# A change to a kernel

A Trainium2 kernel in raw Bass. Each change is traced through the code before it is run; then its result is given, and at the end why.

## The inputs

From the reference program:

~~~python
D_MODEL = 1024
BATCH = 1
SEQ = 512
DEPTH = 1
HEAD_DIM = 64
ATTN_HEADS = 8
ATTN_WIDTH = ATTN_HEADS * HEAD_DIM
ROPE_DIM = HEAD_DIM // 4
ROPE_THETA = 500000.0
DILATED_PATTERNS = ((128, 1), (512, 4), (2048, 16))
HG_HEADS = 4
HG_EXPAND = 128
HG_VDIM = 128
HG_KDIM = HG_HEADS * HG_EXPAND
HG_WIDTH = HG_HEADS * HG_VDIM
HG_CHUNK = 64
MIX_WIDTH = ATTN_WIDTH + HG_WIDTH
IN_SIZES = (ATTN_WIDTH, ATTN_WIDTH, ATTN_WIDTH, HG_KDIM, HG_KDIM, HG_WIDTH, HG_WIDTH)
IN_COLS = sum(IN_SIZES)
D_FF = 2816
EPS = 1e-6
NEG_INF = -1e30
DEPTH_2 = 2
N_HEADS = 8
N_KV = 2
HPG = N_HEADS // N_KV
ATTN_W = N_HEADS * HEAD_DIM
KV_W = N_KV * HEAD_DIM
CONV_CH = D_MODEL - ATTN_W
CONV_W = 3
D_MIX = ATTN_W + CONV_CH
CMP_BLOCK = 32
CMP_STRIDE = 16
CMP_HIDDEN = 256
SEL_BLOCK = 64
SEL_TOPN = 16
WINDOW = 512
WIN_QBLOCK = 128
SEL_QCHUNK = 64
N_EXPERTS = 8
TOP_K = 2
D_FF_EXPERT = 1408
N_DENSE = (DEPTH_2 + 1) // 2
N_MOE = DEPTH_2 // 2
ALPHA = (2 * DEPTH_2) ** 0.25
LN_EPS = 1e-5
def setup_inputs(seed=0):
    out = dict(first_inputs(seed))
    for name, value in second_inputs(seed + 1).items():
        if name != "x":
            out[name + "_2"] = value
    return out
def setup_inputs(seed=0):
    import zlib
    import numpy as np
    out = dict(_drawn_inputs(seed))
    spreads = {}
    factors = {'ffn1_norm': 3.188,
     'q_norm': 8.0,
     'k_norm': 8.0,
     'hg_out_norm': 4.497,
     'ffn2_norm': 5.525,
     'cmp_pos_2': 5.023,
     'cmp_b1_2': 8.0,
     'cmp_b2_2': 8.0}
    for name, (base, spread) in spreads.items():
        noise = np.random.default_rng([zlib.crc32(name.encode()), seed]).standard_normal(out[name].shape)
        drawn = base * np.exp(spread * noise) if base else spread * noise
        out[name] = jnp.asarray(drawn.astype(out[name].dtype))
    for name, factor in factors.items():
        out[name] = (out[name] * factor).astype(out[name].dtype)
    return out
~~~

## The kernel

This version passes the check below. Parts that the changes do not touch are left out, as marked.

~~~python
from contextlib import ExitStack
import numpy as np
import concourse.bass as bass
from concourse import mybir
F32 = mybir.dt.float32
F32R = mybir.dt.float32r
I32 = mybir.dt.int32
U32 = mybir.dt.uint32
ALU = mybir.AluOpType
ACT = mybir.ActivationFunctionType
AX = mybir.AxisListType
P = 128
S = 512
NT = S // P
D = 1024
KD = D // P
FF = 2816 // P
FF_PARTS = (12, 10)
HD = 64
HEADS = 8
SCALE = float(HD) ** -0.5
# ... lines 22 to 29 left out
NE = 8
FE = 1408 // P
CAP = 160
WIDE = 256
TAIL = CAP - P
# ... lines 35 to 44 left out
UPS = 12
NI = UPS + 6
RAWS, SPLITS = 6, 3
# ... lines 48 to 54 left out
    at, col = 0, {}
# ... lines 56 to 94 left out
def build(nc, t, out, stop="all"):
    sizes, first = stream_plan(stop)
    full = stop == "all"
    with ExitStack() as ctx:
# ... lines 99 to 120 left out
        with ExitStack() as mid:
# ... lines 122 to 147 left out
            with ExitStack() as mid2:
# ... lines 149 to 161 left out
                vcz = sb("vcz", [P, 2, 4, HD], on=mid2)
# ... lines 163 to 171 left out
        with ExitStack() as moe:
            gg_hi = sb("gg_hi", [P, FE, P], F32R, on=moe)
            gg_lo = sb("gg_lo", [P, FE, P], F32R, on=moe)
            hm = sb("hm", [P, FE, P], on=moe)
            xtok = sb("xtok", [P, NT, D], on=moe)
            raw_m = sb("raw_m", [P, RAWS, 2 * D], on=moe)
            wmh = sb("wmh", [P, SPLITS, 2 * D], F32R, on=moe)
            wml = sb("wml", [P, SPLITS, 2 * D], F32R, on=moe)
            lastrow = sb("lastrow", [P, 2 * D], on=moe)
            xrow = sb("xrow", [P, D], on=moe)
            xrow_t = sb("xrow_t", [TAIL, D], on=moe)
            xg_hi = sb("xg_hi", [P, KD, P], F32R, on=moe)
            xg_lo = sb("xg_lo", [P, KD, P], F32R, on=moe)
            xg_tail = sb("xg_tail", [P, KD, TAIL], on=moe)
            sil = sb("sil", [P, 2, 256], on=moe)
            sil_tail = sb("sil_tail", [P, 2, HD], on=moe)
            hm_tail = sb("hm_tail", [P, 3, P], on=moe)
            gg_tail = sb("gg_tail", [P, 3, P], on=moe)
            y_rows = sb("y_rows", [P, D], on=moe)
# ... lines 191 to 212 left out
        ps = ctx.enter_context(nc.psum_tensor("ps", [P, 8, S], F32))
# ... lines 214 to 242 left out
        split_base, at = {}, 0
# ... lines 244 to 283 left out
        def spread(c, g, i):
            return slice(g * HD, g * HD + HD), 4 + 2 * (c % 2), slice(i * P, (i + 1) * P), slice(0, (i + 1) * P)
        def recurrent(buf, h):
            return buf[:, h // 2, ITEM + (h % 2) * S:ITEM + (h % 2 + 1) * S]
        def pe_block1_mixer(pe):
# ... lines 289 to 412 left out
            def product(d):
# ... lines 414 to 422 left out
                for j in range(i + 2):
                    tiles = 2 if j <= i else 1
                    for g in range(2):
                        h = 2 * c + g
                        mm = nc.tensor.matmul(ps[g * HD:(g + 1) * HD, 6 + c % 2, (i + 2 - tiles) * P:(i + 2) * P],
                                              vtok[:, h // 4, j, (h % 4) * HD:(h % 4 + 1) * HD],
# ... lines 429 to 768 left out
        def pe_mixer(pe, l):
# ... lines 770 to 811 left out
            for g in range(2):
                for hh in range(2):
                    mm = nc.tensor.matmul(ps[0:NCMP, KEYS + 1, g * HD:(g + 1) * HD], hid[:, 1, hh, g * NCMP:(g + 1) * NCMP],
# ... lines 815 to 818 left out
            for i in range(NT):
                for c in range(4):
                    for part, src in enumerate((qh, ql)):
                        for g in range(2):
                            rows, at = slice(g * HD, g * HD + HD), (i % 2) * 256 + c * 2 * NPAD
# ... lines 824 to 826 left out
            def scores(s):
# ... lines 828 to 833 left out
                for product in range(3):
                    for g in range(2):
                        rows = slice(g * HD, g * HD + HD)
# ... lines 837 to 860 left out
            def product(d):
# ... lines 862 to 868 left out
                for j in range(i + 1):
                    for g in range(2):
                        mm = nc.tensor.matmul(ps[g * HD:(g + 1) * HD, 6 + t % 2, c * P:(c + 2) * P],
                                              vgate[:, j, 128 * b + g * HD:128 * b + (g + 1) * HD],
# ... lines 873 to 875 left out
                if d % 4 == 3:
                    pe.wait_ge(c_copied, t0 + t + 1)
                    for c in range(4):
                        for g in range(2):
                            mm = nc.tensor.matmul(ps[g * HD:(g + 1) * HD, 6 + t % 2, c * P:(c + 1) * P], vcz[:, g, c],
# ... lines 881 to 980 left out
        def dve_mixer(dve, chain, l):
# ... lines 982 to 985 left out
            for j in range(4):
                n = na + j
                ahead(dve_split, n, n % 2, n // 2, ITEM, j, 4)
                if j == 0:
# ... lines 990 to 992 left out
                    for kv in range(2):
# ... lines 994 to 996 left out
                        for g in range(2):
                            src = ps[g * HD:(g + 1) * HD, 4 * (n % 2) + kv].rearrange("p (m c r) -> p c m r", c=8, r=2)
                            for par in range(2):
                                rows = slice(par * HD, par * HD + HD)
                                for ch in range(2):
                                    ins = nc.vector.tensor_tensor(
                                        wnf[rows, 8 * ch:8 * ch + 8, g], src[:, :, ch:ch + NCMP, par],
                                        pos[rows, kv, 8 * ch:8 * ch + 8].unsqueeze(2).to_broadcast([HD, 8, NCMP]), ALU.add)
# ... lines 1005 to 1007 left out
                        if kv:
                            dve.sem_inc(evac_done, 1)
# ... lines 1010 to 1023 left out
            for j in range(4):
# ... lines 1025 to 1027 left out
                if j % 2 == 0:
                    dve.sem_inc(evac_done, 1)
# ... lines 1030 to 1039 left out
                dve.sem_inc(d_hidden, 1)
# ... lines 1041 to 1058 left out
            def conv_out(q):
# ... lines 1060 to 1067 left out
                dve.sem_inc(v_conv, 1)
            half_split(nb + 1, 0)
            dve.wait_ge(d_small, l + 1)
            for g in range(2):
                rows = slice(g * HD, g * HD + HD)
                nc.vector.tensor_scalar(kcf[rows, 0:NCMP], ps[rows, KEYS, g * NCMP:(g + 1) * NCMP], vec(f"cmp_b2k{l}")[rows], None,
                                        ALU.add).then_inc(d_chain, 1)
                for c in range(4):
                    ins = nc.vector.tensor_tensor(vcz[c * 32:c * 32 + NCMP, g, c], ps[0:NCMP, KEYS + 1, g * HD:(g + 1) * HD], b2v,
# ... lines 1077 to 1165 left out
            return cs[:, g].rearrange("p i c n -> p (i c n)")
        m_turned, m_rows, m_logits, m_logits_out, m_folded, m_pair, m_pair_exp, m_picked, m_ranks, m_list = (sem(n) for n in (
            "m_turned", "m_rows", "m_logits", "m_logits_out", "m_folded", "m_pair", "m_pair_exp", "m_picked", "m_ranks", "m_list"))
        tables3, rows_stored = sem("tables3"), sem("rows_stored")
        e_raw = [sem(f"e_raw{i}") for i in range(RAWS)]
        e_hi, e_lo, e_done, e_pick, e_index, e_gidx, e_gather, e_xturn, e_xhi, e_xlo, e_xtail = (sem(n) for n in (
            "e_hi", "e_lo", "e_done", "e_pick", "e_index", "e_gidx", "e_gather", "e_xturn", "e_xhi", "e_xlo", "e_xtail"))
        e_silu, e_glu, e_turn, e_ghi, e_gtail, e_glo, e_next, e_sidx, e_y_act, e_y_dve, e_scatter, e_stored = (sem(n) for n in (
            "e_silu", "e_glu", "e_turn", "e_ghi", "e_gtail", "e_glo", "e_next", "e_sidx", "e_y_act", "e_y_dve", "e_scatter", "e_stored"))
        e_cols, e_empty, e_wide, e_ready = sem("e_cols"), sem("e_empty"), sem("e_wide"), sem("e_ready")
        lastrow_loaded = sem("lastrow_loaded")
        y_loaded = [sem(f"y_loaded{i}") for i in range(NT)]
        f_stat, f_rstd, f_row = sem("f_stat"), sem("f_rstd"), sem("f_row")
        NP_AT = PLAN - 1
        at = 0
        tab = {}
        for name, width in MTAB:
            tab[name] = mtab[:, at:at + width]
            at += width
        iota, upper, ones, iota8, fold = (tab[n] for n in ("iota", "upper", "ones", "iota8", "fold"))
        router = tab["router"].rearrange("p (k e) -> p k e", e=32)
        rows_dram = nc.dram_tensor("token_rows", [S, D], F32, kind="Internal").ap()
        y_dram = nc.dram_tensor("expert_rows", [2 * S + CAP + 8, D], F32, kind="Internal").ap()
        y_quarters = y_dram.rearrange("r (g c) -> (r g) c", g=4)
        def up_size(grp):
            return 256 if grp < 4 else 192
        def ways(j):
            return 4 if j < 2 else 3
        def moe_size(n):
            n %= NI
            return 8 * up_size(n // 2) if n < UPS else D * min(2, FE - 2 * (n - UPS))
        def sp_moe(sp):
            def load(expert, n):
                src = t["moe"][bass.ds(expert * NI + n, 1) if not isinstance(expert, int) else slice(expert * NI + n, expert * NI + n + 1)]
                sp.dma_start(raw_m[:, n % RAWS, 0:moe_size(n)],
                             src.rearrange("o p c -> (o p) c")[:, 0:moe_size(n)]).then_inc(e_raw[n % RAWS], 16)
            sp.wait_ge(evac_done, len(sizes))
            for n in range(RAWS):
                load(0, n)
            sp.dma_start(lastrow[:], t["lastrow"].to_broadcast([P, 2 * D])).then_inc(lastrow_loaded, 16)
            for tt in range(NT):
                sp.wait_ge(m_rows, 2 * tt + 2)
                sp.dma_start(rows_dram[tt * P:(tt + 1) * P], xtok[:, tt]).then_inc(rows_stored, 16)
            for n in range(RAWS, NI):
                sp.wait_ge(e_done, n - RAWS + 1)
                load(0, n)
            sp.wait_ge(m_list, 1)
            passes = sp.value_load(plan[0:1, 0, NP_AT:NP_AT + 1], min_val=NE, max_val=NE + EXTRA)
            with sp.Fori(0, passes - 1) as q:
                expert = sp.value_load(plan[0:1, 1, bass.ds(q + 1, 1)], min_val=0, max_val=NE - 1)
                for n in range(NI):
                    sp.wait_ge(e_done, q * NI + (NI + n - RAWS + 1))
                    load(expert, n)
            last = sp.value_load(plan[0:1, 1, NP_AT:NP_AT + 1], min_val=NE - 1, max_val=NE + EXTRA - 1)
            for n in range(2):
                sp.wait_ge(e_done, last * NI + (NI + n - RAWS + 1))
                sp.sem_inc(e_raw[n], 16)
            sp.wait_ge(e_scatter, passes * 32)
            for tt in range(NT):
                for c in range(2):
                    sp.dma_start(raw_m[:, 2 + tt, c * D:(c + 1) * D],
                                 y_dram[c * S + tt * P:c * S + (tt + 1) * P]).then_inc(y_loaded[tt], 16)
            for tt in range(NT):
                sp.wait_ge(f_row, tt + 1)
                sp.dma_start(out[tt * P:(tt + 1) * P], xtok[:, tt]).then_inc(stored, 16)
            sp.wait_ge(stored, 16 * NT)
        def pool_moe(pool):
            pool.wait_ge(n_bias, KD)
            pool.dma_start(mtab[:], t["mtab"]).then_inc(tables3, 16)
            def gather():
                pool.indirect_dma_start(xrow[:], None, rows_dram, bass.IndirectOffsetOnAxis(ap=gidx[:, 0:1], axis=0)).then_inc(e_gather, 16)
                pool.indirect_dma_start(xrow_t[:], None, rows_dram,
                                        bass.IndirectOffsetOnAxis(ap=gidx[0:TAIL, 1:2], axis=0)).then_inc(e_gather, 16)
            pool.wait_ge(e_gidx, 1)
            pool.wait_ge(rows_stored, 16 * NT)
            gather()
            pool.wait_ge(m_list, 1)
            passes = pool.value_load(plan[0:1, 0, NP_AT:NP_AT + 1], min_val=NE, max_val=NE + EXTRA)
            with pool.Fori(0, passes) as p:
                pool.wait_ge(e_gidx, p + 2)
# ... lines 1246 to 1252 stand in the diff
                pool.indirect_dma_start(y_dram, bass.IndirectOffsetOnAxis(ap=sidx[:, 0:1], axis=0), y_rows[:], None).then_inc(e_scatter, 16)
                pool.indirect_dma_start(y_quarters, bass.IndirectOffsetOnAxis(ap=sidx[:, 1:2], axis=0), y_tail[:], None).then_inc(e_scatter, 16)
                pool.wait_ge(e_scatter, p * 32 + 32)
                pool.sem_inc(e_stored, 1)
        def pe_moe(pe):
            pe.wait_ge(tables3, 16)
            for k in range(KD):
                g = k % 4
                pe.wait_ge(n_bias, k + 1)
                mm = nc.tensor.matmul(ps[32 * g:32 * g + 32, 4], router[:, k], xT[:, k], start=(k < 4), stop=(k >= 4))
            mm.then_inc(m_logits, 1)
            def turn_rows(b):
                tt, kh = b // 2, b % 2
                if b >= 4:
                    pe.wait_ge(m_rows, b - 3)
                for kk in range(4):
                    mm = nc.tensor.transpose(ps[:, b % 4, kk * P:(kk + 1) * P], xT[:, 4 * kh + kk, tt * P:(tt + 1) * P], ident)
                mm.then_inc(m_turned, 1)
            for b in range(4):
                turn_rows(b)
            pe.wait_ge(m_logits_out, 1)
            for tt in range(NT):
                mm = nc.tensor.matmul(ps[:, 5, tt * NE:(tt + 1) * NE], logits_t[:, tt * P:(tt + 1) * P], fold, start=True, stop=True)
            mm.then_inc(m_folded, 1)
            for b in range(4, 8):
                turn_rows(b)
            pe.wait_ge(m_picked, 1)
            for tt in range(NT + 1):
                for s in range(tt + 1 if tt < NT else NT):
                    mm = nc.tensor.matmul(ps[:, 6, tt * NE:(tt + 1) * NE], upper if s == tt else ones, picked[:, s],
                                          start=(s == 0), stop=(s == min(tt, NT - 1)))
            mm.then_inc(m_ranks, 1)
            def index(p):
                pe.wait_ge(e_pick, p + 1)
                if not isinstance(p, int):
                    pe.wait_ge(e_gtail, p * 3 - 2)
                for part in range(2):
                    for tt in range(NT):
                        mm = nc.tensor.matmul(ps[:, 5, P + 4 * part:P + 4 * part + 4], pick[:, tt, part * P:(part + 1) * P],
                                              pcol[:, tt], start=(tt == 0), stop=(tt == NT - 1))
                mm.then_inc(e_index, 1)
            def turn_x(p, part):
                pe.wait_ge(e_gather, p * 32 + 32)
                for k in range(4):
                    mm = nc.tensor.transpose(ps[:, part, k * P:(k + 1) * P],
                                             xrow[:, (4 * part + k) * P:(4 * part + k + 1) * P], ident)
                if part:
                    for k in range(KD):
                        mm = nc.tensor.transpose(ps[:, 2, k * TAIL:(k + 1) * TAIL], xrow_t[:, k * P:(k + 1) * P],
                                                 ident[0:TAIL, 0:TAIL])
                mm.then_inc(e_xturn, 1)
            index(0)
            turn_x(0, 0)
            turn_x(0, 1)
# ... lines 1307 to 1330 stand in the diff
                    for k in range(4):
                        kk = 4 * half + k
                        cols = slice(2 * w * k, 2 * w * (k + 1))
                        dst = ps[:, grp % 2, 0:2 * w]
# ... lines 1335 to 1343 stand in the diff
                        pe.wait_ge(e_next, p + 2)
                    for g in range(ways(j)):
# ... lines 1346 to 1395 stand in the diff
                act.wait_ge(m_turned, b + 1)
                nc.scalar.copy(xtok[:, tt, kh * S:(kh + 1) * S], ps[:, b % 4]).then_inc(m_rows, 1)
            act.wait_ge(m_pair, 1)
            nc.scalar.activation(pair[:, 0], pair[:, 0], ACT.Exp).then_inc(m_pair_exp, 1)
            def split(p, n, ahead=0):
                act.wait_ge(e_raw[n % RAWS], ((p + ahead) * (NI // RAWS) + (n // RAWS + 1)) * 16)
                if not (isinstance(p, int) and n < SPLITS):
                    act.wait_ge(e_done, (p + ahead) * NI + (n - SPLITS + 1))
                cols = slice(0, moe_size(n))
                nc.scalar.copy(wmh[:, n % SPLITS, cols], raw_m[:, n % RAWS, cols]).then_inc(e_hi, 1)
            def x_hi_part(p, part):
                act.wait_ge(e_xturn, p * 2 + (part + 1))
                dst = xg_hi[:, 4 * part:4 * part + 4].rearrange("p k c -> p (k c)")
                nc.scalar.copy(dst, ps[:, part]).then_inc(e_xhi, 1)
                if part:
# ... lines 1411 to 1416 stand in the diff
            passes = act.value_load(plan[0:1, 0, NP_AT:NP_AT + 1], min_val=NE, max_val=NE + EXTRA)
            with act.Fori(0, passes) as p:
                def silu(grp):
                    w, rows = up_size(grp), 32 * ways(grp // 2)
                    act.wait_ge(e_done, p * NI + (2 * grp + 2))
                    nc.scalar.activation(sil[:, grp % 2, 0:w], ps[:, grp % 2, 0:w], ACT.Silu)
                    nc.scalar.activation(sil_tail[0:rows, grp % 2], ps[0:rows, 2 + grp % 2, 0:HD],
                                         ACT.Silu).then_inc(e_silu, 1)
                def hidden(j):
                    act.wait_ge(e_turn, p * 3 + (j + 1))
                    n = ways(j)
                    nc.scalar.copy(gg_hi[:, 4 * j:4 * j + n].rearrange("p k c -> p (k c)"), ps[:, 4, 0:n * P]).then_inc(e_ghi, 1)
                    nc.scalar.copy(gg_tail[:, j, 0:32 * n], ps[:, 5, 0:32 * n]).then_inc(e_gtail, 1)
                for n in range(NI):
                    if n % 2 == 0 and 2 <= n <= UPS:
                        silu(n // 2 - 1)
                    if n in (6, 10, 14):
                        hidden((n - 6) // 4)
                    if n == 14:
                        x_hi_part(p + 1, 0)
                    if n == 16:
                        x_hi_part(p + 1, 1)
                    if n + 2 < NI:
                        split(p, n + 2)
                    else:
                        split(p, n + 2 - NI, 1)
                act.wait_ge(e_done, p * NI + NI)
                act.wait_ge(e_sidx, p + 1)
                nc.scalar.activation(y_rows[:, 0:S], ps[:, 6], ACT.Copy, scale=cur[:, 0:1])
                nc.scalar.activation(y_tail[:], ps[:, 3, 0:256], ACT.Copy, scale=cur[:, 1:2]).then_inc(e_y_act, 1)
            act.preload_act_table_set(LN_EXP)
            for tt in range(NT):
                act.wait_ge(f_stat, tt + 1)
                chain.then(nc.scalar.activation(mv[:, tt, 2:3], mv[:, tt, 1:2], ACT.Ln, bias=LN_EPS))
                nc.scalar.activation(mv[:, tt, 3:4], mv[:, tt, 2:3], ACT.Exp, scale=-0.5).then_inc(f_rstd, 1)
        def dve_moe(dve, chain):
            dve.wait_ge(m_logits, 1)
            nc.vector.tensor_copy(logits_t[:], ps[:, 4]).then_inc(m_logits_out, 1)
            nc.vector.memset(pcol.rearrange("p t (a b) -> p t a b", b=2)[:, :, 1, 1:2], 1.0)
            nc.vector.tensor_copy(pcol[:, :, 1], tab["ids"])
            dve.wait_ge(m_folded, 1)
            chain.then(nc.vector.tensor_copy(rt[:, 0], ps[:, 5, 0:NT * NE]))
            lg, top = (rt[:, i].rearrange("p (t e) -> p t e", e=NE) for i in (0, 1))
            for tt in range(NT):
                ins = nc.vector.max(top[:, tt], lg[:, tt])
            chain.then(ins)
            for tt in range(NT):
                ins = nc.vector.max_index(top_at[:, tt], top[:, tt], lg[:, tt])
            chain.then(ins)
            chain.then(nc.vector.tensor_copy(rt[:, 2], top_at.rearrange("p t e -> p (t e)")))
            at = rt[:, 2].rearrange("p (t e) -> p t e", e=NE)
            nc.vector.tensor_tensor(pair[:, 0], top[:, :, 1], top[:, :, 0], ALU.subtract).then_inc(m_pair, 1)
            wide = [P, NT, NE]
            iota_b = iota8.unsqueeze(1).to_broadcast(wide)
            is1, is2 = (rt[:, i].rearrange("p (t e) -> p t e", e=NE) for i in (3, 4))
            nc.vector.tensor_tensor(is1, iota_b, at[:, :, 0:1].to_broadcast(wide), ALU.is_equal)
            chain.then(nc.vector.tensor_tensor(is2, iota_b, at[:, :, 1:2].to_broadcast(wide), ALU.is_equal))
            nc.vector.tensor_tensor(picked[:], is1, is2, ALU.add).then_inc(m_picked, 1)
            dve.wait_ge(m_pair_exp, 1)
            chain.then(nc.vector.tensor_scalar(pair[:, 1], pair[:, 0], 1.0, None, ALU.add))
            chain.then(nc.vector.reciprocal(pair[:, 2], pair[:, 1]))
            chain.then(nc.vector.tensor_tensor(pair[:, 3], pair[:, 0], pair[:, 2], ALU.mult))
            by_token = tables[:, :, :, 1].rearrange("p e t -> p t e")
            nc.vector.scalar_tensor_tensor(by_token, is2, float(S), tab["ids"].unsqueeze(2).to_broadcast(wide), ALU.mult, ALU.add)
            chain.then(nc.vector.tensor_tensor(is1, is1, pair[:, 2].unsqueeze(2).to_broadcast(wide), ALU.mult))
            chain.then(nc.vector.tensor_tensor(is2, is2, pair[:, 3].unsqueeze(2).to_broadcast(wide), ALU.mult))
            chain.then(nc.vector.tensor_tensor(tables[:, :, :, 0].rearrange("p e t -> p t e"), is1, is2, ALU.add))
            dve.wait_ge(m_ranks, 1)
            chain.then(nc.vector.scalar_tensor_tensor(rt[:, 5], ps[:, 6, 0:NT * NE], 1.0,
                                                      picked.rearrange("p t e -> p (t e)"), ALU.add, ALU.mult))
            for r in range(BLOCKS):
                ins = nc.vector.tensor_scalar(ranks[:, r * NE:(r + 1) * NE].rearrange("p e t -> p t e"),
                                              rt[:, 5].rearrange("p (t e) -> p t e", e=NE), -1.0 - r * CAP, None, ALU.add)
            chain.then(ins)
            def choose(p, row, expert):
                nc.vector.tensor_copy(pcol.rearrange("p t (a b) -> p t a b", b=2)[:, :, :, 0],
                                      tables[:, expert].rearrange("p o t a -> p (o t) a"))
                nc.vector.tensor_copy(rank_col[:], ranks[:, row].rearrange("p o t -> p (o t)")).then_inc(e_cols, 1)
                dve.wait_ge(e_cols, p + 1)
                for tt in range(NT):
# ... lines 1497 to 1527 left out
            def split(p, n, ahead=0):
                dve.wait_ge(e_hi, (p + ahead) * NI + (n + 1))
                cols = slice(0, moe_size(n))
                nc.vector.tensor_tensor(wml[:, n % SPLITS, cols], raw_m[:, n % RAWS, cols], wmh[:, n % SPLITS, cols].bitcast(F32),
# ... lines 1532 to 1539 left out
            dve.sem_inc(e_stored, 1)
            dve.sem_inc(e_glo, 1)
# ... lines 1542 to 1545 left out
            with dve.Fori(0, passes) as p:
                def glu(grp):
                    w, j, b = up_size(grp), grp // 2, grp % 2
                    ng = ways(j)
                    dve.wait_ge(e_silu, p * 6 + (grp + 1))
                    nc.vector.tensor_tensor(hm[:, 4 * j:4 * j + ng, HD * b:HD * (b + 1)],
                                            sil[:, b, 0:w].rearrange("p (g c) -> p g c", g=ng),
                                            ps[:, b, w:2 * w].rearrange("p (g c) -> p g c", g=ng), ALU.mult)
                    nc.vector.tensor_tensor(hm_tail[0:32 * ng, j, HD * b:HD * (b + 1)], sil_tail[0:32 * ng, b],
                                            ps[0:32 * ng, 2 + b, HD:P], ALU.mult).then_inc(e_glu, 1)
                def hidden(j):
                    dve.wait_ge(e_ghi, p * 3 + (j + 1))
                    n = ways(j)
                    cols = slice(4 * j, 4 * j + n)
                    nc.vector.tensor_tensor(gg_lo[:, cols].rearrange("p k c -> p (k c)"), ps[:, 4, 0:n * P],
                                            gg_hi[:, cols].rearrange("p k c -> p (k c)").bitcast(F32), ALU.subtract).then_inc(e_glo, 1)
# ... lines 1562 to 1568 left out
                for n in range(NI):
                    if n % 2 == 0 and 2 <= n <= UPS:
# ... lines 1571 to 1577 left out
                    if n + 2 < NI:
                        split(p, n + 2)
                    else:
                        split(p, n + 2 - NI, 1)
# ... lines 1582 to 1591 left out
                dve.wait_ge(e_done, p * NI + NI)
                nc.vector.tensor_scalar(y_rows[:, S:D], ps[:, 7], cur[:, 0:1], None, ALU.mult).then_inc(e_y_dve, 1)
            def finish(tt):
                dve.wait_ge(f_rstd, tt + 1)
                chain.then(nc.vector.scalar_tensor_tensor(xtok[:, tt], xtok[:, tt], mv[:, tt, 0:1], lastrow[:, 0:D],
                                                          ALU.subtract, ALU.mult))
                nc.vector.scalar_tensor_tensor(xtok[:, tt], xtok[:, tt], mv[:, tt, 3:4], lastrow[:, D:2 * D],
                                               ALU.mult, ALU.add).then_inc(f_row, 1)
            dve.wait_ge(lastrow_loaded, 16)
            for tt in range(NT):
                dve.wait_ge(y_loaded[tt], 32)
                chain.then(nc.vector.scalar_tensor_tensor(xtok[:, tt], xtok[:, tt], ALPHA, raw_m[:, 2 + tt, 0:D], ALU.mult, ALU.add))
                chain.then(nc.vector.tensor_tensor(xtok[:, tt], xtok[:, tt], raw_m[:, 2 + tt, D:2 * D], ALU.add))
# ... lines 1605 to 1703 left out
        def _(act):
# ... lines 1705 to 1745 left out
            def ffn(name, ups, after=None):
                for part, count in enumerate(FF_PARTS):
                    n0 = first[f"{name}_up{part}"]
                    u0 = ups + (FF_PARTS[0] if part else 0)
                    def up(n, slot, half, j):
                        ahead(act_split, n, slot, half, ITEM, j, count)
                        if name in RMS:
                            if isinstance(j, int) and j == 0 and part == 0:
                                rms_rstd(name)
                            act.wait_ge(u_ready, j + (u0 + 1))
                            src = scaled[:, slot, 0]
                        else:
                            act.wait_ge(item_done, n + 1)
                            src = ps[:, 4 * slot]
                        nc.scalar.activation(silu_t[:, slot], src, ACT.Silu).then_inc(silu_ready, 1)
                        if name in RMS:
                            act.wait_ge(gated_ready, j + (u0 + 1))
                        else:
                            act.wait_ge(evac_done, n + 1)
                        dst = ah[:, j] if isinstance(j, int) else ah[:, bass.ds(j, 1)].rearrange("p o s -> p (o s)")
                        nc.scalar.copy(dst, gated[:, slot]).then_inc(hidden_hi, 1)
                    item_loop(act, n0, count, up, peel_last=True, peel_first=part == 0)
                    size = 2 * count * TILE
                    def down(n, slot, half, j):
                        ahead(act_split, n, slot, half, size, j, 4)
                        if part and after:
                            act.wait_ge(evac_done, n + 1)
                            for c in (2 * j, 2 * j + 1):
                                rms_hi(after, c)
                                rms_square(after, c)
                    if part and after:
                        for j in range(4):
                            n = first[f"{name}_down{part}"] + j
                            down(n, n % 2, n // 2, j)
                    else:
                        item_loop(act, first[f"{name}_down{part}"], 4, down, peel_last=True)
# ... lines 1782 to 1834 left out
        def _(dve):
# ... lines 1836 to 1858 left out
            def ffn(name, ups, old, new, after=None):
                for part, count in enumerate(FF_PARTS):
                    n0 = first[f"{name}_up{part}"]
                    u0 = ups + (FF_PARTS[0] if part else 0)
                    def up(n, slot, half, j):
                        ahead(dve_split, n, slot, half, ITEM, j, count)
                        u = j + u0
                        if name in RMS:
                            if isinstance(j, int) and j == 0 and part == 0:
                                dve.wait_ge(r_rstd, RMS[name] + 1)
                            dve.wait_ge(item_done, n + 1)
                            nc.vector.tensor_tensor(scaled[:, slot, 0], ps[:, 4 * slot], rstd[:], ALU.mult).then_inc(u_ready, 1)
                            nc.vector.tensor_tensor(scaled[:, slot, 1], ps[:, 4 * slot + 1], rstd[:], ALU.mult).then_inc(evac_done, 1)
                            dve.wait_ge(silu_ready, u + 1)
                            dve.wait_ge(evac_done, n + 1)
                            nc.vector.tensor_tensor(gated[:, slot], silu_t[:, slot], scaled[:, slot, 1],
                                                    ALU.mult).then_inc(gated_ready, 1)
                            dve.wait_ge(gated_ready, u + 1)
                        else:
                            dve.wait_ge(silu_ready, u + 1)
                            if not (isinstance(u, int) and u < 2):
                                dve.wait_ge(hidden_lo, u - 1)
                            nc.vector.tensor_tensor(gated[:, slot], silu_t[:, slot], ps[:, 4 * slot + 1],
                                                    ALU.mult).then_inc(evac_done, 1)
                        dve.wait_ge(hidden_hi, u + 1)
                        if isinstance(j, int):
                            hi, lo = ah[:, j], al[:, j]
                        else:
                            hi, lo = (a[:, bass.ds(j, 1)].rearrange("p o s -> p (o s)") for a in (ah, al))
                        nc.vector.tensor_tensor(lo, gated[:, slot], hi.bitcast(F32),
                                                ALU.subtract).then_inc(hidden_lo, 1)
                    item_loop(dve, n0, count, up, peel_last=True, peel_first=part == 0)
                    size = 2 * count * TILE
                    def down(n, slot, half, j):
                        ahead(dve_split, n, slot, half, size, j, 4)
                        add_to_x(n, slot, j, old if part == 0 else 1.0, new)
                        if part and after:
                            dve.wait_ge(evac_done, n + 1)
                            for c in (2 * j, 2 * j + 1):
                                rms_lo(after, c)
                    if part and after:
                        for j in range(4):
                            n = first[f"{name}_down{part}"] + j
                            down(n, n % 2, n // 2, j)
                    else:
                        item_loop(dve, first[f"{name}_down{part}"], 4, down, peel_last=True)
# ... lines 1905 to 1974 left out
        def _(pe):
# ... lines 1976 to 1997 left out
            def columns(stage, count, chunks, hi_x, lo_x, ready, base, order=None, rms=None):
                order = order or range(chunks)
                def step(n, slot, half, j):
# ... lines 2001 to 2003 left out
                    for i, k in enumerate(order) if eager else ():
# ... lines 2005 to 2007 left out
                        for m in range(2):
                            tile = slice((m * chunks + k) * TILE, (m * chunks + k + 1) * TILE)
                            mm = split_product(ps[:, 4 * slot + m], wh[:, slot, tile], wl[:, slot, tile],
                                               hi_x[:, k], lo_x[:, k], i, chunks - 1)
                    for m in range(2) if not eager else ():
                        for k in range(chunks):
                            tile = slice((m * chunks + k) * TILE, (m * chunks + k + 1) * TILE)
                            mm = split_product(ps[:, 4 * slot + m], wh[:, slot, tile], wl[:, slot, tile],
                                               hi_x[:, k], lo_x[:, k], k, chunks - 1)
# ... lines 2017 to 2099 left out
def expert_layout(wg, wu, wd):
    w = np.zeros((NE, NI, P, 2 * D), np.float32)
    starts = [0, 256, 512, 768, 1024, 1216, 1408]
    for grp in range(6):
        cols = slice(starts[grp], starts[grp + 1])
        both = np.concatenate([wg[:, :, cols], wu[:, :, cols]], axis=2)
        width = both.shape[2]
        both = both.reshape(NE, 2, 4, P, width).transpose(0, 1, 3, 2, 4)
        w[:, 2 * grp:2 * grp + 2, :, 0:4 * width] = both.reshape(NE, 2, P, 4 * width)
    order = [[starts[2 * j + b] + HD * g + c for b in range(2) for c in range(HD)] for j in range(3) for g in range(4 if j < 2 else 3)]
    rows = wd[:, np.array(order).reshape(-1)].reshape(NE, FE, P, D)
    for c in range(FE):
        w[:, UPS + c // 2, :, (c % 2) * D:(c % 2 + 1) * D] = rows[:, c]
    return w.reshape(NE * NI, P, 2 * D)
def shape_constants():
# ... lines 2115 to 2118 left out
    consts[:, ONES_D:ONES_D + P] = 1.0 / D
    consts[:, ONES_H:ONES_H + P] = (p // HD == q // HD) / HD
    half = HD // 8
    d = q % HD
# ... lines 2123 to 2136 left out
    for h in range(2):
        for i in range(half):
            rope[h * HD + i, 0], rope[h * HD + half + i, 0] = cos[i], cos[i]
            rope[h * HD + i, 1], rope[h * HD + half + i, 1] = -sin[i], sin[i]
# ... lines 2141 to 2147 left out
def lay_out(i, stop):
    def cols(w):
        return w.reshape(-1, P).T
    x = np.asarray(i["x"]).reshape(S, D)
# ... lines 2152 to 2155 left out
        at, n = VCOL[name]
# ... lines 2157 to 2183 left out
    for l in range(2 if stop == "all" else 1):
# ... lines 2185 to 2191 left out
        pairs = np.arange(HEADS * HD).reshape(2, 4, HD).transpose(1, 0, 2).reshape(-1)
        u, bg, cg = (w[:, 1304 + 512 * n:1816 + 512 * n] for n in range(3))
        ucg = np.concatenate([u.reshape(D, 4, 1, P), cg.reshape(D, 4, 1, P)], axis=2).reshape(D, D)
# ... lines 2195 to 2201 left out
        w2 = i["cmp_w2_2"][l].reshape(2, 2, P, HD).transpose(0, 2, 1, 3)
# ... lines 2203 to 2222 left out
    t["lastrow"] = np.stack([i["ln2_g_2"][1], i["ln2_b_2"][1]]).reshape(1, 2 * D)
    t["moe"] = expert_layout(i["moe_wg_2"][0], i["moe_wu_2"][0], i["moe_wd_2"][0])
    return t
def kernel(**inputs):
# ... lines 2227 to 2231 left out
    shape = (S, D) if STOP == "all" else (P, KD, S)
# ... lines 2233 to 2235 left out
    return got.reshape(1, S, D) if STOP == "all" else got
STOP = "all"
~~~

## The check

Each version is built for the chip and then run in the instruction-level simulator with its race detector on. The run must end, and the outputs must be finite and agree with the reference within bounds. A version can fail by a data race, a semaphore race, a deadlock, NaN or inf, wrong values, a read of memory that it has not written, or a refusal by the build. The simulator fills memory that was never written with NaN and refuses most reads of bytes that still belong to an earlier tile.

## Change 1, to the kernel above

~~~diff
--- before.py
+++ after.py
@@ -1246,7 +1246,7 @@
                 pool.wait_ge(e_xturn, p * 2 + 2)
                 pool.sem_inc(e_ready, 1)
                 gather()
-                pool.wait_ge(e_y_act, p + 1)
+                pool.wait_ge(e_y_act, p + 2)
                 pool.wait_ge(e_y_dve, p + 1)
                 pool.wait_ge(e_sidx, p + 1)
                 pool.sem_inc(e_ready, 1)
@@ -1307,24 +1307,28 @@
             pe.wait_ge(m_list, 1)
             passes = pe.value_load(plan[0:1, 0, NP_AT:NP_AT + 1], min_val=NE, max_val=NE + EXTRA)
             with pe.Fori(0, passes) as p:
-                def up(n):
+                def loaded(n):
+                    pe.wait_ge(e_raw[n % RAWS], p * (16 * NI // RAWS) + (16 * (n // RAWS) + 16))
+                def up_tail(n):
                     grp, half = n // 2, n % 2
                     w, j = up_size(grp), grp // 2
-                    def tail():
-                        if n == 0:
-                            pe.wait_ge(e_xtail, p + 1)
-                        pe.wait_ge(e_hi, p * NI + (n + 1))
-                        if half == 0 and grp >= 2:
-                            pe.wait_ge(e_glu, p * 6 + (grp - 1))
-                        for k in range(4):
-                            both = raw_m[:, n % RAWS, 2 * w * k:2 * w * (k + 1)].rearrange("p (b c) -> p b c", b=2)
-                            for g in range(ways(j)):
-                                mm = nc.tensor.matmul(ps[32 * g:32 * g + 32, 2 + grp % 2, 0:P], xg_tail[:, 4 * half + k],
-                                                      both[:, :, HD * g:HD * (g + 1)], start=(half == 0 and k == 0),
-                                                      stop=(half == 1 and k == 3))
-                        return mm
-                    if half:
-                        tail()
+                    if n == 0:
+                        pe.wait_ge(e_xtail, p + 1)
+                    loaded(n)
+                    if half == 0 and grp >= 2:
+                        pe.wait_ge(e_glu, p * 6 + (grp - 1))
+                    if n == 2:
+                        pe.wait_ge(e_y_act, p + 1)
+                    for k in range(4):
+                        both = raw_m[:, n % RAWS, 2 * w * k:2 * w * (k + 1)].rearrange("p (b c) -> p b c", b=2)
+                        for g in range(ways(j)):
+                            mm = nc.tensor.matmul(ps[32 * g:32 * g + 32, 2 + grp % 2, 0:P], xg_tail[:, 4 * half + k],
+                                                  both[:, :, HD * g:HD * (g + 1)], start=(half == 0 and k == 0),
+                                                  stop=(half == 1 and k == 3))
+                    return mm
+                def up_full(n):
+                    grp, half = n // 2, n % 2
+                    w = up_size(grp)
                     if n == 0:
                         pe.wait_ge(e_xlo, p * 2 + 2)
                     pe.wait_ge(e_lo, p * NI + (n + 1))
@@ -1335,9 +1339,7 @@
                         nc.tensor.matmul(dst, xg_hi[:, kk], wmh[:, n % SPLITS, cols], start=(kk == 0), stop=False)
                         nc.tensor.matmul(dst, xg_hi[:, kk], wml[:, n % SPLITS, cols], start=False, stop=False)
                         mm = nc.tensor.matmul(dst, xg_lo[:, kk], wmh[:, n % SPLITS, cols], start=False, stop=(kk == KD - 1))
-                    if not half:
-                        mm = tail()
-                    mm.then_inc(e_done, 1)
+                    return mm
                 def turn_hidden(j):
                     pe.wait_ge(e_glu, p * 6 + (2 * j + 2))
                     if j == 1:
@@ -1346,50 +1348,60 @@
                         nc.tensor.transpose(ps[:, 4, g * P:(g + 1) * P], hm[:, 4 * j + g], ident)
                     rows = 32 * ways(j)
                     nc.tensor.transpose(ps[:, 5, 0:rows], hm_tail[0:rows, j], ident[0:rows, 0:rows]).then_inc(e_turn, 1)
-                def down(n):
-                    first_c = 2 * (n - UPS)
-                    chunks = range(first_c, min(first_c + 2, FE))
-                    def tail():
-                        pe.wait_ge(e_hi, p * NI + (n + 1))
-                        pe.wait_ge(e_gtail, p * 3 + (first_c // 4 + 1))
-                        if n == UPS:
-                            pe.wait_ge(e_glu, p * 6 + 6)
-                        for c in chunks:
-                            for g in range(4):
-                                at = (c - first_c) * D + g * 256
-                                mm = nc.tensor.matmul(ps[32 * g:32 * g + 32, 3, 0:256],
-                                                      gg_tail[:, c // 4, TAIL * (c % 4):TAIL * (c % 4 + 1)],
-                                                      raw_m[:, n % RAWS, at:at + 256], start=(c == 0), stop=(c == FE - 1))
-                        return mm
-                    if n % 2:
-                        tail()
-                    pe.wait_ge(e_glo, p * 3 + (first_c // 4 + 2))
+                def chunks_of(n):
+                    return range(2 * (n - UPS), min(2 * (n - UPS) + 2, FE))
+                def down_tail(n):
+                    loaded(n)
+                    pe.wait_ge(e_gtail, p * 3 + (chunks_of(n)[0] // 4 + 1))
+                    if n == UPS:
+                        pe.wait_ge(e_glu, p * 6 + 6)
+                    for c in chunks_of(n):
+                        for g in range(4):
+                            at = (c - chunks_of(n)[0]) * D + g * 256
+                            mm = nc.tensor.matmul(ps[32 * g:32 * g + 32, 3, 0:256],
+                                                  gg_tail[:, c // 4, TAIL * (c % 4):TAIL * (c % 4 + 1)],
+                                                  raw_m[:, n % RAWS, at:at + 256], start=(c == 0), stop=(c == FE - 1))
+                    return mm
+                def down_full(n):
+                    pe.wait_ge(e_glo, p * 3 + (chunks_of(n)[0] // 4 + 2))
                     pe.wait_ge(e_lo, p * NI + (n + 1))
-                    for c in chunks:
+                    for c in chunks_of(n):
                         for half in range(2):
-                            at = (c - first_c) * D + half * S
+                            at = (c - chunks_of(n)[0]) * D + half * S
                             cols = slice(at, at + S)
                             dst = ps[:, 6 + half]
                             nc.tensor.matmul(dst, gg_hi[:, c], wmh[:, n % SPLITS, cols], start=(c == 0), stop=False)
                             nc.tensor.matmul(dst, gg_hi[:, c], wml[:, n % SPLITS, cols], start=False, stop=False)
                             mm = nc.tensor.matmul(dst, gg_lo[:, c], wmh[:, n % SPLITS, cols], start=False, stop=(c == FE - 1))
-                    if n % 2 == 0:
-                        mm = tail()
-                    mm.then_inc(e_done, 1)
-                for n in range(UPS):
-                    up(n)
-                    if n in (5, 9):
+                    return mm
+                for n in range(0, UPS, 4):
+                    up_full(n)
+                    up_full(n + 1)
+                    if n:
                         turn_hidden(n // 4 - 1)
-                    if n == 7:
+                    up_tail(n).then_inc(e_done, 1)
+                    up_tail(n + 1).then_inc(e_done, 1)
+                    up_tail(n + 2)
+                    up_tail(n + 3)
+                    up_full(n + 2).then_inc(e_done, 1)
+                    up_full(n + 3).then_inc(e_done, 1)
+                    if n == 4:
                         index(p + 1)
-                for n in range(UPS, NI):
-                    down(n)
-                    if n == UPS + 1:
-                        turn_hidden(2)
-                    if n == UPS + 1:
-                        turn_x(p + 1, 0)
-                    if n == UPS + 3:
-                        turn_x(p + 1, 1)
+                down_full(UPS)
+                down_full(UPS + 1)
+                turn_hidden(2)
+                turn_x(p + 1, 0)
+                down_tail(UPS).then_inc(e_done, 1)
+                down_tail(UPS + 1).then_inc(e_done, 1)
+                down_tail(UPS + 2)
+                down_tail(UPS + 3)
+                down_full(UPS + 2).then_inc(e_done, 1)
+                down_full(UPS + 3).then_inc(e_done, 1)
+                turn_x(p + 1, 1)
+                down_full(UPS + 4)
+                down_tail(UPS + 4).then_inc(e_done, 1)
+                down_tail(UPS + 5)
+                down_full(UPS + 5).then_inc(e_done, 1)
         def act_moe(act, chain):
             for b in range(8):
                 tt, kh = b // 2, b % 2
@@ -1411,6 +1423,7 @@
                     nc.scalar.copy(xg_tail.rearrange("p k c -> p (k c)"), ps[:, 2, 0:KD * TAIL]).then_inc(e_xtail, 1)
             split(0, 0)
             split(0, 1)
+            act.sem_inc(e_y_act, 1)
             x_hi_part(0, 0)
             x_hi_part(0, 1)
             act.wait_ge(m_list, 1)
~~~

### Trace

1. The hunks in order.
- `pool_moe`: the wait on `e_y_act` before the scatters goes from `p + 1` to `p + 2`.
- `pe_moe`: `up` becomes `up_tail` (banks 2 and 3, reads `raw_m`) and `up_full` (banks 0 and 1, reads `wmh`/`wml`). The tail waits on `e_raw` through `loaded(n)` instead of `e_hi`. `up_tail(2)` also waits `e_y_act >= p + 1`.
- `down` becomes `down_tail` (bank 3) and `down_full` (banks 6 and 7), with the same swap of `e_hi` for `e_raw`.
- The loop body is reordered: `turn_hidden` and `turn_x(p + 1, 0)` move, and the `e_done` increments are attached by hand.
- `act_moe`: `act.sem_inc(e_y_act, 1)` is added before the loop.

2. `e_y_act` counts. ACT seeds 1, and pass p's `y_tail` activation adds 1. After pass 0 the value is 2 and Pool needs 2; after pass 3 it is 5 and Pool needs 5. PE in pass p needs p+1, which is the seed plus the p earlier passes. Could another increment meet PE's wait early? The increment of pass p itself follows `act.wait_ge(e_done, p * NI + NI)`, and PE reaches that only after `up_tail(2)`. Closed. The seed is a sequencer increment that certifies no data: in pass 0 no earlier y read exists.

3. `loaded(n)`. NI=18 and RAWS=6, so the value is `p*48 + 16*(n//6) + 16`. Item 0 waits 16, item 6 waits 32, item 12 waits 48; in pass 1 item 0 waits 64. ACT's formula `((p)*3 + n//6 + 1)*16` gives the same numbers. Could a later load on the same semaphore supply part of the 16? Load 12 waits `e_done >= 7`, which means item 6 is finished. In the next pass, load 0 waits `e_done >= q*18+13`, after item 12. No two loads of one slot are in flight. SP's closing `sem_inc(e_raw[n], 16)` waits for items 12 and 13 of the last pass, after PE's last waits on those slots. Closed.

4. `e_done` meaning. For the group n=0 PE runs full 0, full 1, tail 0 (+1), tail 1 (+1), tail 2, tail 3, full 2 (+1), full 3 (+1). Each increment sits on the later of that item's two parts, and the tensor engine page of the Trainium skill says matmuls complete in program order. Groups 0, 4 and 8 give 12. The downs give: tail 12, tail 13, full 14, full 15, tail 16, full 17, which is 6. The total is 18. Each full part waits `e_lo`, so ACT's and DVE's reads of `raw_m` are also finished before SP reloads a slot.

5. What did the removed `e_hi` wait protect besides the load? `up_tail(2)` writes bank 3, and ACT reads `ps[:, 3, 0:256]` at the end of the previous pass. Formerly `e_hi >= p*18+3` came from ACT's `split(p, 2)` after that read. Now `e_y_act >= p+1` comes from the read itself. Closed. `up_tail(0)` writes bank 2, whose last reader is the `xg_tail` copy; `e_xtail >= p+1` covers it. In pass 0 the `xtok` copies from banks 0 to 3 precede `split(0, 0)` on ACT, whose FIFO order and `e_hi`→`e_lo` chain reach `up_full(0)`.

6. Banks 2 and 3 inside a pass. Tail 4 waits `e_glu >= 6p+1`, tail 6 waits +2, tail 8 +3, tail 10 +4, in each case the last reader of its own bank. ACT's read of that bank precedes `e_silu`, hence `e_glu`. Tail 12 waits +6, so bank 3 is free from grp 5. While tails 2 and 3 run on bank 3, `silu(0)` uses banks 0 and 2. No shared bank.

7. Banks 0 and 1. `up_full(4)` has no `e_glu` wait; it waits `e_lo >= 18p+5`. DVE produces that in iteration 2. The call to `glu(0)` there lies in lines left out, but the `if n % 2 == 0 and 2 <= n <= UPS` branch stands before the split. That wait and its producer are unchanged. Next pass, `up_full(0)` waits `e_xlo >= 2p+2`, which covers the readers of the transposed x.

8. Banks 4 and 5. `turn_hidden(2)` now precedes `down_tail(12)`. The old `e_hi >= 18p+14` of item 13's tail placed it behind ACT's `hidden(1)`. Is bank 5 now overwritten under that copy? `down_full(13)` waits `e_lo >= 18p+14`; DVE's split waits `e_hi >= 18p+14`, and ACT makes that at n=11, after `hidden(1)` at n=10. Closed. `turn_hidden(1)` after `up_full(9)` has `e_lo >= 18p+10`, from ACT n=7, after `hidden(0)` at n=6; `index(p + 1)` also waits `e_gtail >= 3p+1`. `turn_hidden(0)` follows the previous pass's waits of item 16: `e_glo` at its full part and `e_gtail` +3 at its tail.

9. Deadlock over splits. Split n waits `e_done >= n-2` on ACT. Full 1 runs with the count at 0 in the pass and needs none. Full 5 runs with 4 and needs 3; full 9 with 8 needs 7; full 13 with 12 needs 11. Full 3 runs with 3 and needs 1. Full 15 runs with 15 and needs 13. Full 17 runs with 17 and needs 15. Next pass's splits 0 and 1 need 16 and 17 of this pass. The tails read ahead: tail 7 needs load 7, which needs `e_done >= 2`, and 6 are done. All meet.

10. Deadlock over `silu` and `hidden`. `turn_hidden(0)` needs `glu(1)`, so `silu(1)` with `e_done >= 4`, and 4 are done. `turn_hidden(1)` needs count 8 and has 8. `turn_hidden(2)` needs `silu(5)`, count 12, and has 12. ACT at n=13 blocks for count 13, which `down_tail(12)` gives; it needs only `e_gtail` +1, load 12 and `e_glu` +6. `down_tail(14)` needs `e_gtail` +2, from `hidden(1)`. `down_full(14)` needs `e_glo` +3 in total, also available.

11. `turn_hidden(1)` waits `e_next >= p+2` with count 8, where it formerly had 10. ACT can then reach split 10 but not split 11 (count 9). If DVE raised `e_next` only behind split 11, this would hang. The lines that raise it are left out. `index(p + 1)`, which seems to feed it, is still issued with count 8, so an early position is plausible but not shown.

12. `turn_x(p + 1, 0)` now waits for the gather with count 12. Pool's first waits are `e_gidx >= p+2` and `e_xturn >= 2p+2`; the latter is from the previous pass. DVE can reach split 14 by then. The place of `e_gidx` is left out; the printed lines show no cycle. Bank 0 is free because `turn_hidden(2)` waited `e_glu` +6. The xg operands' last readers are items 10 and 11, earlier on PE.

13. Accumulation flags. Tail 0 starts and tail 1 stops with no other start in bank 2 between; 2/3, 4/5 and the rest likewise. Bank 3 holds one group over items 12 to 17, per quadrant, and the interleaved transposes go to banks 0, 1, 2 and 4, 5. `chunks_of(17)` is range(10, 11), offset 0, within `moe_size(17)` = D. Shapes and operands are unchanged.

14. Weighing. The riskiest new access is `up_tail(2)` on bank 3 against ACT's `y_tail` read, closed by `pe.wait_ge(e_y_act, p + 1)` with its seed. The remaining doubt is a hang at `e_next` or `e_gidx`, which no printed line establishes. The forecast is that the version passes.

Verdict before the run: it passes the check (chance of passing: 79 in 100).

### Result

The version passed the check. It also gave the right result on a Trainium2 chip.

## Why change 1 passed

A near version failed with a data race:

~~~text
PsumBankConflict: PSUM bank conflict (core 0): PE WRITE(ps) and the earlier Activation READ(ps) both use PSUM bank 3, partitions 0-31, and nothing orders them: the earlier instruction is Activation instruction #941 and engine PE is only synchronized with Activation instructions through #939.
Prior Instruction I-3450 : ACT Activation out=[dt.float32@y_tail_set:[[256, 128], [1, 256]]] in=[dt.float32@ps_set+1536:[[4096, 128], [1, 256]], 0, dt.float32@cur_set+1:[[2, 128], [1, 1]], 0] func=ActivationFunctionType.Copy  update:S[e_y_act]++1
[cut]
~~~

From that version to this one:

~~~diff
--- before.py
+++ after.py
@@ -1247,5 +1247,5 @@
                 pool.sem_inc(e_ready, 1)
                 gather()
-                pool.wait_ge(e_y_act, p + 1)
+                pool.wait_ge(e_y_act, p + 2)
                 pool.wait_ge(e_y_dve, p + 1)
                 pool.wait_ge(e_sidx, p + 1)
@@ -1318,4 +1318,6 @@
                     if half == 0 and grp >= 2:
                         pe.wait_ge(e_glu, p * 6 + (grp - 1))
+                    if n == 2:
+                        pe.wait_ge(e_y_act, p + 1)
                     for k in range(4):
                         both = raw_m[:, n % RAWS, 2 * w * k:2 * w * (k + 1)].rearrange("p (b c) -> p b c", b=2)
@@ -1422,4 +1424,5 @@
             split(0, 0)
             split(0, 1)
+            act.sem_inc(e_y_act, 1)
             x_hi_part(0, 0)
             x_hi_part(0, 1)
~~~

The new order runs `up_tail(n + 2)` before `up_full(n + 2)`. For n = 0, `up_tail(2)` therefore opens a group in bank 3 without item 2's `e_lo` wait. The change also replaces the tail's `e_hi` wait with `loaded(n)`, which for item 2 proves that the load has landed but not that ACT's read of the previous pass is complete. The old `e_hi >= 18p+3` came from ACT's split of item 2, which follows the previous pass's read of `ps[:, 3, 0:256]`. The last split that `up_full(1)` proves, item 1's, precedes that read.

The near version shows the gap. Its message names a PE write after the earlier read `ps_set+1536` into `y_tail_set`; 1536 is 3 × 512, so bank 3. PE knew of Activation only through #939, and the read is #941. The PE instruction is not named; it is likely the first matmul of `up_tail(2)` (g = 0, partitions 0-31).

`if n == 2: pe.wait_ge(e_y_act, p + 1)` closes it, because the semaphore is raised by that read itself. Pass 0 has no earlier read, so `act.sem_inc(e_y_act, 1)` supplies the count. Pool's wait then has to be `p + 2`, or the seed would let its `e_y_act` wait pass before ACT's writes of that pass, and `e_y_dve` and `e_sidx` do not show that ACT has written `y_rows[:, 0:S]` and `y_tail` (not run).

The rule comes from the message and the PSUM page: two engines on one bank and quadrant must be ordered.

The trace in hindsight. The forecast was right. Step 5 decided it: it found what the dropped `e_hi` wait had protected in bank 3 and named the wait that replaces it; step 2 settled the seed and Pool's shifted count.

The counts recompute: 18 `e_done` increments per pass, split n waiting for n-2, and `e_hi` 18p+3 for item 2.

Steps 7, 11 and 12 rested on left-out DVE lines, and step 11's "seems to feed it" was a guess. The pass shows that the earlier `e_next` and `e_gidx` waits do not hang on this run; the chip run also gave the right result.

To carry over. When a matmul group is moved ahead or its wait is changed from "split done" to "load landed", check which earlier read of the same PSUM bank on the other engine the old wait also covered. If a seeded semaphore replaces it, recount every other waiter on it.
